# A change to a kernel

A Trainium2 kernel in raw Bass. Each change is traced through the code before it is run; then its result is given, and at the end why.

## The inputs

From the reference program:

~~~python
D_MODEL = 1024
BATCH = 1
SEQ = 512
DEPTH = 2
N_META = 16
BLOCK = 128
EPS = 1e-6
FOX_HEADS = 8
FOX_HEAD_DIM = 64
MLA_HEADS = 8
MLA_Q_RANK = 256
MLA_KV_RANK = 128
MLA_NOPE_DIM = 64
MLA_ROPE_DIM = 32
MLA_V_DIM = 64
ROPE_THETA = 10000.0
SWA_Q_HEADS = 8
SWA_KV_HEADS = 2
SWA_HEAD_DIM = 64
WINDOW = 128
N_BRANCH = 3
BRANCH_WIDTH = FOX_HEADS * FOX_HEAD_DIM
D_FF = 2816
CONV_WIDTH = 3
IN_SPLITS = (FOX_HEADS * FOX_HEAD_DIM, FOX_HEADS * FOX_HEAD_DIM, FOX_HEADS * FOX_HEAD_DIM, FOX_HEADS,
             MLA_Q_RANK, MLA_KV_RANK, MLA_ROPE_DIM,
             SWA_Q_HEADS * SWA_HEAD_DIM, SWA_KV_HEADS * SWA_HEAD_DIM, SWA_KV_HEADS * SWA_HEAD_DIM,
             N_BRANCH * D_MODEL)
IN_WIDTH = sum(IN_SPLITS)
kernel_name = 'hybrid_fox_mla_swa_convffn'
_drawn_inputs = setup_inputs
def setup_inputs(seed: int = 0) -> dict:
    key = jax.random.key(seed)
    ks = jax.random.split(key, 23)
    f32 = jnp.float32
    nrm = lambda k, shape, s: jax.random.normal(k, shape, f32) * s
    gain = lambda k, shape: 1.0 + 0.1 * jax.random.normal(k, shape, f32)
    return {
        'x': nrm(ks[0], (BATCH, SEQ, D_MODEL), 1.0),
        'meta_tokens': nrm(ks[1], (N_META, D_MODEL), 1.0),
        'norm1_g': gain(ks[2], (DEPTH, D_MODEL)),
        'w_in': nrm(ks[3], (DEPTH, D_MODEL, IN_WIDTH), D_MODEL ** -0.5),
        'fox_forget_b': 3.0 + 0.1 * jax.random.normal(ks[4], (DEPTH, FOX_HEADS), f32),
        'fox_q_g': gain(ks[5], (DEPTH, FOX_HEAD_DIM)),
        'fox_k_g': gain(ks[6], (DEPTH, FOX_HEAD_DIM)),
        'mla_q_a_g': gain(ks[7], (DEPTH, MLA_Q_RANK)),
        'mla_w_q_up': nrm(ks[8], (DEPTH, MLA_Q_RANK, MLA_HEADS * (MLA_NOPE_DIM + MLA_ROPE_DIM)), MLA_Q_RANK ** -0.5),
        'mla_kv_a_g': gain(ks[9], (DEPTH, MLA_KV_RANK)),
        'mla_w_kv_up': nrm(ks[10], (DEPTH, MLA_KV_RANK, MLA_HEADS * (MLA_NOPE_DIM + MLA_V_DIM)), MLA_KV_RANK ** -0.5),
        'mla_q_g': gain(ks[11], (DEPTH, MLA_NOPE_DIM + MLA_ROPE_DIM)),
        'mla_k_g': gain(ks[12], (DEPTH, MLA_NOPE_DIM + MLA_ROPE_DIM)),
        'swa_q_g': gain(ks[13], (DEPTH, SWA_HEAD_DIM)),
        'swa_k_g': gain(ks[14], (DEPTH, SWA_HEAD_DIM)),
        'swa_sinks': nrm(ks[15], (DEPTH, SWA_Q_HEADS), 0.5),
        'w_branch': nrm(ks[16], (DEPTH, N_BRANCH, BRANCH_WIDTH, D_MODEL), BRANCH_WIDTH ** -0.5),
        'w_o': nrm(ks[17], (DEPTH, D_MODEL, D_MODEL), D_MODEL ** -0.5),
        'norm2_g': gain(ks[18], (DEPTH, D_MODEL)),
        'ffn_w_up': nrm(ks[19], (DEPTH, D_MODEL, 2 * D_FF), D_MODEL ** -0.5),
        'ffn_conv_w': nrm(ks[20], (DEPTH, CONV_WIDTH, 2 * D_FF), CONV_WIDTH ** -0.5),
        'ffn_conv_b': nrm(ks[21], (DEPTH, 2 * D_FF), 0.02),
        'ffn_w_down': nrm(ks[22], (DEPTH, D_FF, D_MODEL), D_FF ** -0.5),
    }
def setup_inputs(seed=0):
    import zlib
    import numpy as np
    out = dict(_drawn_inputs(seed))
    spreads = {}
    factors = {'fox_forget_b': 31.056,
     'mla_q_a_g': 4.684,
     'mla_kv_a_g': 2.97,
     'mla_q_g': 4.521,
     'mla_k_g': 4.714,
     'swa_q_g': 2.956,
     'swa_k_g': 2.999,
     'swa_sinks': 26.602,
     'ffn_conv_b': 2.684,
     'fox_k_g': 3.095}
    for name, (base, spread) in spreads.items():
        noise = np.random.default_rng([zlib.crc32(name.encode()), seed]).standard_normal(out[name].shape)
        drawn = base * np.exp(spread * noise) if base else spread * noise
        out[name] = jnp.asarray(drawn.astype(out[name].dtype))
    for name, factor in factors.items():
        out[name] = (out[name] * factor).astype(out[name].dtype)
    return out
~~~

## The kernel

This version passes the check below. Parts that the changes do not touch are left out, as marked.

~~~python
import concourse.bass as bass
import numpy as np
from concourse import mybir
F32 = mybir.dt.float32
F32R = mybir.dt.float32r
ALU = mybir.AluOpType
ACT = mybir.ActivationFunctionType
P = 128
D = 1024
DEPTH = 2
SEQ = 512
META = 16
T = META + SEQ
TH = T // 2
TK = T + 2
KD = D // P
HEADS = 8
HD = 64
ROPE = 32
MQ = HD + ROPE
D_FF = 2816
FT = D_FF // P
EPS = 1e-6
NEG = -1.0e30
BIG = 3.0e38
PAIRS = HEADS // 2
KT = SEQ // P
MAX_PLACE = (None, 0, 2, 1)
FOX, MLA, SWA = range(3)
JOBS = [(FOX, p) for p in range(PAIRS)] + [(SWA, p) for p in range(PAIRS)] + [(MLA, p) for p in range(PAIRS)]
FIRST_JOB = {FOX: 0, SWA: PAIRS, MLA: 2 * PAIRS}
SWA_PAIRS = (0, 2, 1, 3)
SWA_HEADS = [2 * p + e for p in SWA_PAIRS for e in range(2)]
BLK = 8
CW = BLK * P
RAW, SPLIT = 2, 3
AHEAD = 2
OT_RING = 6
G_RING = 4
PT_RING = 3
ZERO_FIRST = [0, 2, 4, 6]
ZERO_STEP = 2
OFF = np.cumsum([0, 512, 512, 512, 8, 256, 128, 32, 512, 128, 128])
O_FQ, O_FK, O_FV, O_FF, O_CQ, O_CKV, O_KR, O_SQ, O_SK, O_SV, O_GATE = (int(v) for v in OFF)
PC_N1, PC_N2 = 0, 8
PC_FQ, PC_FK, PC_QA, PC_KVA, PC_MQ, PC_MK, PC_SQ, PC_SK, PC_MKN = 16, 17, 18, 20, 21, 22, 23, 24, 25
GAINS = 26
PC_FB = 26
PC_SINK = 27
PC_SB = 35
PC_CW = 43
PC_CB = PC_CW + 3 * 2 * FT
PC_ALL = PC_CB + 2 * FT
WIDE = 528
SWM = META + 2 * P
CC_ID = 0
CC_ONE = CC_ID + P
CC_PAIR = CC_ONE + P
CC_GF = CC_PAIR + P
CC_ZERO = CC_GF + GAINS
CC_FIRST = CC_ZERO + 1
CC_WIDE = CC_FIRST
CC_SWM = CC_WIDE + WIDE
CC_BAND = CC_SWM + SWM
CC_TRI = CC_BAND + 1
CC_T0 = CC_BAND + 2 * P
ENDS_K, ENDS_Q, TAIL = META + 1, META + 2, 32
CC_ENDS = CC_T0 + SEQ
CC_ALL = CC_ENDS + 2 * 2 * ENDS_Q
FILL_W = 66
CC_CS = CC_ALL
CC_STORED = CC_CS + T
MEAN_OF = {"fq": HD, "fk": HD, "sq": HD, "sk": HD, "cq": 2 * P, "ckv": P, "mq": MQ, "mk": MQ}
NORMED = ("fq", "fk", "sq", "sk", "cq", "ckv", "mq", "mk")
BLOCKS = {"ff": KD, "fq": KD, "fk": KD, "fv": KD, "cq": KD, "ckv": KD, "sq": KD, "sk": KD, "sv": KD,
          "mq": 2, "mk": 1, "mv": 1, "g": KD, "y": PAIRS}
G_STORED_IN_H = {4: 0, 5: 1, 6: 4, 7: 5}
Y_LAST = [4, 5, 6, 7, 0, 1, 2, 3]
STAT_LAG = 2
NORM_LAG = 4
RS_LEAD = 14
BEGIN = [66, 100, 127, 158, 194, 224, 255, 284, 325, 355, 388, 424]
ORDER = 'gF0 fk0 fv0 fq1 gF2 fk1 fq2 fk2 fv1 fv2 fq3 gF1 fk3 sq0 fv3 gF3 sk sq1 sq2 sv gF6 yF1 gF4 sq3 gF5 yF0 cq0 cq1 gF7 yF2 yF4 ckv yF5 yF6 mq1 yF3 mv0 mq0 yF7 gS0 mk0 gS1 mv1 mq2 gS3 gS2 mq3 yS1 mk1 gS5 mq4 yS0 mv2 gS4 mq5 yS2 mk2 gS6 mq6 yS3 gS7 yS4 mq7 yS5 mk3 gM0 gM5 mv3 yS6 yS7 gM6 gM1 gM4 gM2 gM7 gM3'
M_LEAD = 25
M_STEP = 2.0
NT_LEAD = 4
ST_HEAD = 7
PV_LAG = 3
ST_END = 10
ZEROS = 4
ZERO_AT = 17
FIRST_STAT = 1
FIRST_LEAD = 15
FIRST_STEP = 0.7
START = [9, 18, 10, 24, 14, 22, 15]
LAG = {('dve', 'M'): 1, ('act', 'O'): -1, ('pool', 'high'): 1, ('act', 'head copy'): 1, ('dve', 'rope'): 3, ('dve', 'join'): 3, ('act', 'high'): 1, ('act', 'layer stat'): 2, ('pe', 'RS'): -1, ('pool', 'extras2'): -4, ('pool', 'zero low'): -3, ('pe', 'PVM'): -1, ('pe', 'PV'): -1, ('act', 'VE'): -1, ('act', 'RS'): -2, ('pe', 'layer stat'): 3, ('dve', 'rope2'): 3, ('act', 'rope'): -2, ('sp', 'extras'): -3, ('dve', 'MM'): 0, ('dve', 'decay'): -3, ('pool', 'head copy'): 1, ('act', 'PVM'): -2, ('pe', 'M'): 1, ('act', 'decay'): 2, ('dve', 'decay2'): 1, ('act', 'STM'): -1, ('act', 'ST'): -1, ('pool', 'ones'): -3, ('dve', 'turn'): 2, ('pe', 'NT'): 1, ('dve', 'recip'): -2, ('dve', 'heads'): -1, ('pool', 'zero values'): 1, ('dve', 'layer stat'): -2, ('act', 'tanh'): 2, ('pool', 'extras'): -4, ('pe', 'MM'): 1}
NUDGE = {}
LATE = {'sk': 3, 'cq': 8, 'fv': 1, 'fq': 1, 'mq': 1, 'mv': 0, 'fk': 0, 'mk': 2, 'sv': 1, 'ckv': 3, 'sq': 1}
# ... lines 99 to 119 left out
    for window in range(2):
# ... lines 121 to 125 left out
    def factor(n, extra=1.0):
        return -extra / (2.0 * n)
# ... lines 128 to 136 left out
def position_rows():
    out = np.zeros((1 + HEADS, 2, TK), np.float32)
    out[0, 0] = 1.0
    out[0, 1, 0:T] = np.arange(T)
    for h, head in enumerate(SWA_HEADS):
        slope = 2.0 ** -(head + 1)
        out[1 + h, 0, 1:T + 1] = slope * np.arange(T)
        out[1 + h, 1, 1:T + 1] = -slope
    return out
class Signal:
    def __init__(self, nc, name, counts):
        self.sem = nc.alloc_semaphore(name)
        self.name, self.n = name, 0
        self.known = counts[name] if counts else None
        self.marks = {}
    def tick(self, key, by=1):
        self.n += by
        self.marks[key] = self.n
        return by
    def at(self, *key):
        return self.known[key] if self.known else 1
class Tile:
    def __init__(self, kind, m, i):
        self.kind, self.m, self.i = kind, m, i
        self.nk = BLOCKS[kind]
        self.slot = i % 2
        self.freed = None
        self.joint = None
        self.n = None
        self.raw = None
def label(step):
    return " ".join(f"{x.kind}{x.m}" if isinstance(x, Tile) else str(x) for x in step if not isinstance(x, dict))
def mixer_plan():
    tiles, order, start, end = [], [], {}, {}
    def tile(kind, m=0):
        t = Tile(kind, m, len(tiles))
        tiles.append(t)
        return t
    def run(*ts):
        for t in ts:
            for k in range(t.nk):
                order.append((t, k))
# ... lines 179 to 193 left out
        for before, after in zip(mine, mine[1:]):
# ... lines 195 to 197 left out
    def put(i, rank, *step):
        events.append((i, rank, len(events), step))
    def place(step):
        return step + ({"bank": None, "before": []},)
# ... lines 202 to 294 left out
    for engine in ("pe", "dve", "act", "pool", "sp"):
# ... lines 296 to 346 left out
PLAN = weight_plan(mixer_plan()["order"])
CHUNKS = DEPTH * len(PLAN) // BLK
assert len(PLAN) % BLK == 0
def build(nc, W, H, PRM, CST, POS, OUT, SCR, counts):
    plan = mixer_plan()
    tiles, order = plan["tiles"], plan["order"]
    LB = len(PLAN)
    at = [(nc.sbuf_base + 63) // 64 * 64]
    def sb(name, shape, dt=F32, offset=None):
        size = int(np.prod(shape[1:])) * 4
        if offset is None:
            offset = at[0]
            at[0] += (size + 31) // 32 * 32
        return nc.alloc_sbuf_tensor_at(name, shape, dt, offset=offset)
    xh = sb("xh", [P, KD, T], F32R)
    xl = sb("xl", [P, KD, T], F32R)
    raw = sb("raw", [P, RAW, CW])
# ... lines 364 to 390 left out
    gq = sb("gq", [P, T])
# ... lines 392 to 396 left out
    at[0] = act_at
# ... lines 398 to 400 left out
    at[0] = mixer_end
    rawt = sb("rawt", [P, 3, T])
# ... lines 403 to 430 left out
    ps = [nc.alloc_psum_tensor(f"ps{i}", [P, 1024], F32) for i in range(4)]
# ... lines 432 to 437 left out
    CENTRE = 512 - TH
    SLOTS = (2, 3, 0, 1)
    DN_SLOTS = (2, 3, 0, 1, 0, 1, 2, 3)
    def full(slot):
        return ps[slot][:, CENTRE:CENTRE + T]
    def last_bank(m):
        return ps[SLOTS[m // 2]][:, m % 2 * 512:m % 2 * 512 + SEQ]
    def half(slot, j):
        return ps[slot][:, CENTRE + j * TH:CENTRE + (j + 1) * TH]
    signals = []
    def S(name):
        s = Signal(nc, name, counts)
        signals.append(s)
        return s
    s_first = nc.alloc_semaphore("first_constants_loaded")
    s_cst = nc.alloc_semaphore("constants_loaded")
    s_cs = nc.alloc_semaphore("turns_loaded")
    s_prm = nc.alloc_semaphore("params_loaded")
    s_hin = [nc.alloc_semaphore(f"input_loaded{i}") for i in range(KD // 2)]
    s_out = nc.alloc_semaphore("output_stored")
    s_raw = [nc.alloc_semaphore(f"chunk_loaded{i}") for i in range(RAW)]
    s_hi = nc.alloc_semaphore("chunk_high_part")
    s_lo = nc.alloc_semaphore("chunk_split")
    s_start = nc.alloc_semaphore("chunk_started")
    ready_made = S("small_tiles_ready")
    tile_ready = S("tile_ready")
    residual_updated = S("residual_updated")
    residual_squared = S("residual_squared")
    sum_ready = S("sum_squares_ready")
    high_ready = S("high_part_ready")
    low_ready = S("low_part_ready")
    copied = S("tile_copied")
    squared = S("tile_squared")
    squares_joined = S("latent_squares_joined")
    stat_ready = S("statistic_ready")
    guess_ready = S("rsqrt_guess_ready")
    stat_copied = S("statistic_copied")
    layer_scale = S("layer_scale_ready")
    values_scaled = S("values_scaled")
    raw_taken = S("tile_scaled_down")
    query_turned = S("query_turned")
    rope_copied = S("rope_key_copied")
    rope_scaled = S("rope_key_scaled")
    key_filled = S("key_filled")
    gate_taken = S("gate_copied")
    values_tail = S("values_tail_transposed")
    values_ended = S("values_tail_placed")
    stat_taken = S("statistic_taken")
    normed = S("tile_normed")
    logit_taken = S("decay_logit_taken")
    decay_logit = S("decay_logit")
    decay_log1p = S("decay_log1p")
    decay_ready = S("decay_rows_ready")
    rope_squared = S("rope_key_squared")
    rope_stat = S("rope_key_statistic_ready")
    rope_summed = S("rope_key_sum_copied")
# ... lines 494 to 565 left out
    def value_set(br, p):
        return value_sets.index({FOX: f"fv{p}", SWA: f"sv{p % 2}", MLA: f"mv{p}"}[br])
    def last_job(v):
        return max(j for j, (br, p) in enumerate(JOBS) if value_set(br, p) == v)
    def ot_at(j):
        return j % OT_RING
# ... lines 572 to 590 left out
    def two_groups(row, by, n):
        return bass.AP(row.tensor, row.offset, [row.ap[0], [by, 2], [1, n]])
    def rows_of(br, e):
        if br == MLA:
            return slice(0, MQ), slice(0, MQ + 1)
        if e == 0:
            return slice(0, HD + 2), slice(0, MQ + 1)
        return slice(0, P), slice(0, P)
    def head_rows(br, e):
        return slice(0, MQ) if br == MLA else slice(e * HD, (e + 1) * HD)
    def key_tile(br, t):
        if br == SWA:
            q0 = META if t == 0 else P * t - 2
            return P * t, P, q0, min(T - q0, SEQ if t == 0 else 2 * P)
        q0 = max(META, P * t)
        return 1 + P * t, P, q0, T - q0
    ST_ITEMS = [(e, t) for e in range(2) for t in range(KT)]
    def pt_slot(j, e, t):
        return (j * 2 * KT + e * KT + t) % PT_RING
    def pt_before(j, e, t):
        i = j * 2 * KT + e * KT + t - PT_RING
        return None if i < 0 else (i // (2 * KT), *ST_ITEMS[i % (2 * KT)])
# ... lines 613 to 625 left out
    def gate_tile(m):
        br, d = m
        if br == FOX:
            return merged[:, d, :]
        if br == MLA and d in G_STORED_IN_H:
            return h[:, G_STORED_IN_H[d], :]
        i = d if br == SWA else KD + d
        return gsb[:, i % G_RING, :]
    def gate_before(m):
        br, d = m
        if br == FOX or (br == MLA and d in G_STORED_IN_H):
            return None
        i = (d if br == SWA else KD + d) - G_RING
        return (SWA, i) if 0 <= i < KD else None
    def rows_filled(l, i):
        s, key = (zeroed, (0, 0)) if l == 0 and i == 0 else (filled[i], (l,))
        return s.sem, s.at(*key)
    block = nc.Block()
    with block as blk:
        @blk.sync
        def _(sp):
            def load(n):
                if n >= CHUNKS:
                    return
                if n >= RAW:
                    sp.wait_ge(s_lo, n - RAW + 1)
                sp.dma_start(raw[:, n % RAW, :], W[n, :, :]).then_inc(s_raw[n % RAW], 16)
            def advance(l, i):
                n = l * LB + i
                if n % BLK == 0:
                    load(n // BLK + AHEAD + RAW)
# ... lines 657 to 666 left out
            for l in range(DEPTH):
# ... lines 668 to 704 left out
                last = len(JOBS) - 1
                sp.wait_ge(scores_ready.sem, scores_ready.at(l, last, 1, KT - 1))
                if l > 0:
                    sp.wait_ge(spilled.sem, spilled.at(l - 1))
# ... lines 709 to 726 left out
        def _(pool):
            began = {"last": None}
            def settled():
                if began["last"]:
                    sem, n = began["last"]
                    pool.wait_ge(sem, n)
            def chunk_low(c):
                if c >= CHUNKS:
                    return
                pool.wait_ge(s_hi, c + 1)
                settled()
                for a in range(0, CW, CW // 4):
                    part = slice(a, a + CW // 4)
                    ins = nc.gpsimd.tensor_tensor(wl[c % SPLIT][:, part], raw[:, c % RAW, part],
                                                  wh[c % SPLIT][:, part].bitcast(F32), ALU.subtract)
                ins.then_inc(s_lo, 1)
                began["last"] = (s_lo, c + 1)
            def advance(l, i):
                n = l * LB + i
                if n % BLK == 0:
                    chunk_low(n // BLK + AHEAD)
            def fill(t, lo, hi, i, e, c0, c1, value, by=1):
                settled()
                dst = t[lo:hi, i, e, c0:c1:by]
                ins = nc.gpsimd.tensor_copy(dst, unit[lo:hi, value:value + 1].broadcast_to([hi - lo, (c1 - c0 + by - 1) // by]))
                ins.then_inc(pool_step.sem, pool_step.tick(("fill", pool_step.n)))
                began["last"] = (pool_step.sem, pool_step.n)
# ... lines 754 to 757 left out
            def zero(i, n):
                t, lo, hi, e, c0, c1, value, by = fills[n]
                fill(t, lo, hi, i, e, c0, c1, value, by)
            nc.gpsimd.memset(unit[:, 0:1], 0.0)
            nc.gpsimd.memset(unit[:, 1:2], 1.0).then_inc(pool_step.sem, pool_step.tick(("unit",)))
            began["last"] = (pool_step.sem, pool_step.n)
# ... lines 764 to 769 left out
            for l in range(DEPTH):
                n_blocks = 0
                for s in plan["pool"]:
# ... lines 773 to 775 left out
                    elif s[0] == "first zero":
                        if l == 0 and s[1] == 0:
                            for lo, hi, n, value in ((0, P, 0, 0), (HD, HD + 2, 0, 1), (32, 34, 1, 1), (MQ, MQ + 1, 2, 1), (0, 1, 3, 1)):
# ... lines 779 to 781 left out
                                if value == 0:
                                    dst = dst.rearrange("p a b -> p (a b)")
                                nc.gpsimd.tensor_copy(dst, src).then_inc(patterned.sem, patterned.tick((value, n)))
                                began["last"] = (patterned.sem, patterned.at(value, n))
                    elif s[0] == "zero values":
# ... lines 787 to 791 left out
                        began["last"] = (pool_step.sem, pool_step.n)
# ... lines 793 to 797 left out
                            began["last"] = (pool_step.sem, pool_step.n)
                            settled()
                        nc.gpsimd.memset(vt[:, 0:1], 0.0).then_inc(pool_step.sem, pool_step.tick((l, "values")))
                        began["last"] = (pool_step.sem, pool_step.n)
# ... lines 802 to 813 left out
                    elif s[0] == "extras":
                        j = s[1]
                        if j >= 2:
                            pool.wait_ge(scores_ready.sem, scores_ready.at(l, j - 2, 1, KT - 1))
                            fill(xq, 0, 1, j % 2, 1, 0, T, 0)
                            settled()
# ... lines 820 to 835 left out
                            began["last"] = (pool_step.sem, pool_step.n)
# ... lines 837 to 840 left out
                                began["last"] = (pool_step.sem, pool_step.n)
                        settled()
                        pool.sem_inc(extras_placed.sem, extras_placed.tick((l, j)))
                    elif s[0] == "ones":
                        j = s[1]
                        pool.wait_ge(scores_ready.sem, scores_ready.at(l, j - 2, 1, KT - 1))
                        fill(xk, MQ, MQ + 1, j % 2, 1, 0, TK, 1)
                        settled()
# ... lines 849 to 861 left out
                                began["last"] = (query_low.sem, query_low.n)
# ... lines 863 to 872 left out
                                began["last"] = (key_low.sem, key_low.n)
# ... lines 874 to 878 left out
                            began["last"] = (key_low.sem, key_low.n)
# ... lines 880 to 886 left out
                                began["last"] = (latent_ready.sem, latent_ready.n)
# ... lines 888 to 893 left out
                            began["last"] = (latent_ready.sem, latent_ready.n)
# ... lines 895 to 901 left out
                            began["last"] = (query_low.sem, query_low.n)
# ... lines 903 to 911 left out
                                began["last"] = (key_low.sem, key_low.n)
# ... lines 913 to 918 left out
                        began["last"] = (heads_low.sem, heads_low.n)
# ... lines 920 to 922 left out
        def _(act):
            def copy(out, in_):
                return nc.scalar.activation(out, in_, ACT.Copy)
            table = {"now": None}
            def logarithms():
                if table["now"] != "ln":
                    nc.scalar.preload_act_table_set("natural_log_exp_and_others")
                    table["now"] = "ln"
            def follows(ins):
                ins.then_inc(act_step.sem, act_step.tick(("a", act_step.n)))
                act.wait_ge(act_step.sem, act_step.n)
            def guess_root(n, bias):
                follows(nc.scalar.activation(square[:, :], ssum[:, :], ACT.Ln, scale=1.0 / n, bias=bias))
                follows(nc.scalar.activation(rstd[:, :], square[:, :], ACT.Exp, scale=-0.5))
                return nc.scalar.activation(square[:, :], rstd[:, :], ACT.Square)
            def rsqrt_guess(key, slot, n):
                act.wait_ge(stat_ready.sem, stat_ready.at(*key))
                copy(ssum[:, :], full(slot)).then_inc(stat_copied.sem, stat_copied.tick(key))
                act.wait_ge(stat_copied.sem, stat_copied.at(*key))
                return guess_root(n, epsb[:, 0:1])
            act.dma_start(prm[:, :, :], PRM[:, :, :]).then_inc(s_prm, 16)
            logarithms()
            def high_input(l, k):
                nc.scalar.activation(xh[:, k, :], h[:, k, :], ACT.Identity,
                                     scale=prm[:, l, PC_N1 + k:PC_N1 + k + 1]).then_inc(
                    high_ready.sem, high_ready.tick((l, "n1", k)))
# ... lines 949 to 955 left out
            for l in range(DEPTH):
                for s in plan["act"]:
# ... lines 958 to 963 left out
                    elif s[0] == "done":
                        t = s[1]
                        if t.kind in NORMED:
# ... lines 967 to 969 left out
                            if t.kind == "mq":
                                nc.scalar.activation(sq[0:MQ, t.n % 2, :], full(t.slot)[0:MQ, :],
                                                     ACT.Square).then_inc(squared.sem, squared.tick((l, t.i)))
                            else:
                                for before in raw_before[t.i]:
                                    act.wait_ge(raw_taken.sem, raw_taken.at(l, before))
                                copy(rawt[:, t.raw, :], full(t.slot)).then_inc(copied.sem, copied.tick((l, t.i)))
                                nc.scalar.activation(sq[:, t.n % 2, :], full(t.slot),
                                                     ACT.Square).then_inc(squared.sem, squared.tick((l, t.i)))
                        elif t.kind == "ff":
                            act.wait_ge(tile_ready.sem, tile_ready.at(l, t.i))
# ... lines 981 to 1033 left out
                    elif s[0] == "high":
# ... lines 1035 to 1038 left out
                        if j is not None:
                            if j >= 2:
                                act.wait_ge(scores_ready.sem, scores_ready.at(l, j - 2, 1, KT - 1))
                            else:
                                act.wait_ge(*rows_filled(l, j))
                            if l > 0 and j < 2:
                                act.wait_ge(spilled.sem, spilled.at(l - 1))
                        if t.kind in ("fq", "sq", "fk"):
                            act.wait_ge(raw_taken.sem, raw_taken.at(l, t.i))
                            dst, high, a = (xk, key_high, 1) if t.kind == "fk" else (xq, query_high, 0)
                            for e in range(2):
                                own = slice(e * HD, (e + 1) * HD)
                                copy(dst[own, j % 2, e, a:a + T], here[own, :]).then_inc(high.sem, high.tick((l, j, e)))
                            for e in range(2):
                                own, other = slice(e * HD, (e + 1) * HD), slice((1 - e) * HD, (2 - e) * HD)
# ... lines 1054 to 1081 left out
                    elif s[0] == "kfill":
                        j, e = s[1], s[2]
                        i, kv = j % 2, JOBS[j][1] % 2
                        src = slice(kv * HD, (kv + 1) * HD)
                        act.wait_ge(scores_ready.sem, scores_ready.at(l, j - 2, 1, KT - 1))
                        act.wait_ge(key_low.sem, key_low.at(l, "sk"))
                        own, other = slice(e * HD, (e + 1) * HD), slice((1 - e) * HD, (2 - e) * HD)
                        copy(xk[own, i, e, 1:T + 1], skh[src, :].bitcast(F32))
                        copy(yk[own, i, e, 1:T + 1], skh[src, :].bitcast(F32))
                        copy(yk[other, i, e, 1:T + 1], skl[src, :].bitcast(F32)).then_inc(
                            key_filled.sem, key_filled.tick((l, j)))
                    elif s[0] == "head copy":
# ... lines 1094 to 1106 left out
                        copy(rope_sum[:, j * TH:(j + 1) * TH], banks[place["bank"]][:, 0:TH]).then_inc(
                            rope_summed.sem, rope_summed.tick((l, j)))
                    elif s[0] in ("VT", "VE"):
                        t, second, place = s[1], s[2], s[3]
                        n = value_sets.index(f"{t.kind}{t.m}") + second
                        last = s[0] == "VE"
                        ready = values_tail if last else values_transposed
                        act.wait_ge(ready.sem, ready.at(l, n))
                        act.wait_ge(zeroed.sem, zeroed.at(l, "values"))
                        if n >= 2:
                            j = last_job(n - 2)
                            act.wait_ge(product_done.sem, product_done.at(l, j, 1, KT - 1))
                        window = t.kind == "sv"
                        dst = vx[:, n % 2, :, :].rearrange("p t (c f) -> p t c f", f=HD)
                        src = banks[place["bank"]].rearrange("p (t c f) -> p t c f", c=2, f=HD)
                        for e in range(2):
                            c = second if window else e
                            if last:
                                ins = copy(dst[TAIL:TAIL + ENDS_K, KT, 2 * e, :], src[0:ENDS_K, 0, c, :])
                            else:
                                copy(dst[0:ENDS_K, KT, 2 * e, :], src[0:ENDS_K, 0, c, :])
                                ins = copy(dst[:, 0:KT, 2 * e, :], src[:, 0:KT, c, :])
                        if last:
                            ins.then_inc(values_ended.sem, values_ended.tick((l, t.kind, t.m, second)))
                        else:
                            ins.then_inc(values_placed.sem, values_placed.tick((l, t.kind, t.m, second)))
                    elif s[0] == "NT":
                        j, place = s[1], s[2]
                        br, p = JOBS[j]
                        bank = banks[place["bank"]]
                        act.wait_ge(shift_transposed.sem, shift_transposed.at(l, j))
                        for e in range(2):
                            row = 0 if br != MLA and e == 1 else MQ
                            copy(xq[row:row + 1, j % 2, e, META:META + 3 * P], bank[32 * e:32 * e + 1, 0:3 * P])
                            copy(xq[row:row + 1, j % 2, e, META + 3 * P:T],
                                 bank[HD + 32 * e:HD + 32 * e + 1, P:2 * P])
                            ins = copy(xq[row:row + 1, j % 2, e, 0:META], bank[HD + 32 * e:HD + 32 * e + 1, 0:META])
                        ins.then_inc(shift_placed.sem, shift_placed.tick((l, j)))
                    elif s[0] == "STM":
# ... lines 1146 to 1150 left out
                        bank = banks[s[2]["bank"]]
                        src = bank[0:ENDS_K, 0:2 * HD].rearrange("p (e c) -> p e c", c=HD)
                        if br == SWA:
                            for e in range(2):
                                c = PC_SB + 2 * p + e
                                nc.scalar.activation(ptm[0:ENDS_K, e, 0:ENDS_Q], src[:, e, 0:ENDS_Q], ACT.Exp,
                                                     bias=prm[0:ENDS_K, l, c:c + 1])
                        else:
# ... lines 1159 to 1191 left out
                    elif s[0] == "O":
                        j, e = s[1], s[2]
                        act.wait_ge(product_done.sem, product_done.at(l, j, e, KT - 1))
                        own, other = slice(e * HD, (e + 1) * HD), slice((1 - e) * HD, (2 - e) * HD)
                        act.wait_ge(meta_heads_copied.sem, meta_heads_copied.at(l, j))
# ... lines 1197 to 1202 left out
                def square_residual(which, k):
                    act.wait_ge(residual_updated.sem, residual_updated.at(l, which, k))
                    if k >= 2:
                        act.wait_ge(sum_ready.sem, sum_ready.at(l, which, k - 2))
                    nc.scalar.activation(hsq[:, k % 2, :], h[:, k, :], ACT.Square).then_inc(
                        residual_squared.sem, residual_squared.tick((l, which, k)))
# ... lines 1209 to 1242 left out
        def _(pe):
            def weights(n):
                c = n // BLK
                if n % BLK == 0:
                    pe.wait_ge(s_lo, c + 1)
                a = n % BLK * P
                return wh[c % SPLIT][:, a:a + P], wl[c % SPLIT][:, a:a + P]
            def gemm(n, slot, x_hi, x_lo, first, last, skip=0):
                a_hi, a_lo = weights(n)
                parts = [(half(slot, 0)[:, skip:TH], slice(skip, TH)), (half(slot, 1), slice(TH, T))]
                for j, (out, sl) in enumerate(parts):
                    a = nc.tensor.matmul(out, a_hi, x_hi[:, sl], start=first, stop=False)
                    if n % BLK == 0 and j == 0:
                        a.then_inc(s_start, 1)
                    nc.tensor.matmul(out, a_hi, x_lo[:, sl], start=False, stop=False)
                for out, sl in parts:
                    ins = nc.tensor.matmul(out, a_lo, x_hi[:, sl], start=False, stop=last)
                return ins
            def gemm_in_bank(n, out, x_hi, x_lo, first, last):
                a_hi, a_lo = weights(n)
                a = nc.tensor.matmul(out, a_hi, x_hi, start=first, stop=False)
                if n % BLK == 0:
                    a.then_inc(s_start, 1)
                nc.tensor.matmul(out, a_hi, x_lo, start=False, stop=False)
                return nc.tensor.matmul(out, a_lo, x_hi, start=False, stop=last)
            def stat(slot, rhs, lhs, first=True, last=True):
                for j in range(2):
                    ins = nc.tensor.matmul(half(slot, j), lhs, rhs[:, j * TH:(j + 1) * TH], start=first, stop=last)
                return ins
            def bank_free(l, place):
                for name, key in place["before"]:
                    pe.wait_ge(by_name[name].sem, by_name[name].at(l, *key))
            for l in range(DEPTH):
# ... lines 1276 to 1279 left out
                for s in plan["pe"]:
# ... lines 1281 to 1315 left out
                    elif s[0] == "stat":
                        t = s[1]
                        pe.wait_ge(squared.sem, squared.at(l, t.i))
                        if t.kind == "mq":
                            pe.wait_ge(query_turned.sem, query_turned.at(l, t.i))
                        if t.kind == "cq":
                            pe.wait_ge(squares_joined.sem, squares_joined.at(l))
# ... lines 1323 to 1339 left out
                        nc.tensor.matmul(banks[place["bank"]][:, 0:TH], ones[ROPE:HD, :],
                                         krr[ROPE:HD, j * TH:(j + 1) * TH], start=True, stop=True).then_inc(
                            rope_stat.sem, rope_stat.tick((l, j)))
                    elif s[0] in ("VT", "VE"):
# ... lines 1344 to 1356 left out
                        else:
                            a = c0 + SEQ
                            nc.tensor.transpose(bank[0:ENDS_K, 0:P], vt[:, a:a + ENDS_K], ident).then_inc(
                                values_tail.sem, values_tail.tick((l, n)))
                    elif s[0] in ("M", "MM"):
# ... lines 1362 to 1443 left out
                    elif s[0] == "PVM":
# ... lines 1445 to 1448 left out
                        if kind == "sv" and m == 1:
                            m, second = 0, 1
                        pe.wait_ge(values_placed.sem, values_placed.at(l, kind, m, second))
                        pe.wait_ge(values_ended.sem, values_ended.at(l, kind, m, second))
                        pe.wait_ge(meta_probs_ready.sem, meta_probs_ready.at(l, j))
                        bank_free(l, place)
# ... lines 1455 to 1460 left out
                    elif s[0] == "PV":
# ... lines 1462 to 1466 left out
                        if t == 0:
                            kind, m, second = value_sets[v][0:2], int(value_sets[v][2]), 0
                            if kind == "sv" and m == 1:
                                m, second = 0, 1
                            pe.wait_ge(values_placed.sem, values_placed.at(l, kind, m, second))
                            pe.wait_ge(values_ended.sem, values_ended.at(l, kind, m, second))
                            if e == 1:
                                pe.wait_ge(heads_copied.sem, heads_copied.at(l, j, 0))
# ... lines 1475 to 1481 left out
                pe.wait_ge(shift_placed.sem, shift_placed.at(l, len(JOBS) - 1))
                pe.wait_ge(probs_ready.sem, probs_ready.at(l, len(JOBS) - 1, 1, KT - 1))
                pe.wait_ge(heads_copied.sem, heads_copied.at(l, len(JOBS) - 1, 1))
                pe.wait_ge(meta_heads_copied.sem, meta_heads_copied.at(l, len(JOBS) - 1))
# ... lines 1486 to 1550 left out
        def _(dve):
            def high_part(c):
                if c >= CHUNKS:
                    return
                dve.wait_ge(s_raw[c % RAW], 16 * (c // RAW + 1))
                if c >= SPLIT:
                    dve.wait_ge(s_start, c - SPLIT + 2)
                nc.vector.tensor_copy(wh[c % SPLIT][:, :], raw[:, c % RAW, :]).then_inc(s_hi, 1)
            def advance(l, i):
                n = l * LB + i
                if n % BLK == 0 and n > 0:
                    high_part(n // BLK + AHEAD)
            def step(ins, *key):
                ins.then_inc(dve_step.sem, dve_step.tick(key))
                dve.wait_ge(dve_step.sem, dve_step.at(*key))
            def newton(l, name, n, has_eps=False, out=rstd):
                dve.wait_ge(guess_ready.sem, guess_ready.at(l, name))
                if has_eps:
                    ins = nc.vector.tensor_tensor(square[:, :], ssum[:, :], square[:, :], ALU.mult)
                else:
                    ins = nc.vector.scalar_tensor_tensor(out=square[:, :], in0=ssum[:, :], scalar=n * EPS,
                                                         in1=square[:, :], op0=ALU.add, op1=ALU.mult)
                step(ins, l, "newton", name)
                nc.vector.scalar_tensor_tensor(out=out[:, :], in0=square[:, :], scalar=-3.0 * n, in1=rstd[:, :],
                                               op0=ALU.add, op1=ALU.mult).then_inc(
                    normed.sem, normed.tick((l, name)))
                dve.wait_ge(normed.sem, normed.at(l, name))
            def low_input(l, k):
                dve.wait_ge(high_ready.sem, high_ready.at(l, "n1", k))
                nc.vector.scalar_tensor_tensor(out=xl[:, k, :], in0=h[:, k, :], scalar=prm[:, l, PC_N1 + k:PC_N1 + k + 1],
                                               in1=xh[:, k, :].bitcast(F32), op0=ALU.mult, op1=ALU.subtract).then_inc(
                    low_ready.sem, low_ready.tick((l, "n1", k)))
            def low_of_merged(l, d):
                dve.wait_ge(merged_high.sem, merged_high.at(l, d))
                nc.vector.tensor_tensor(ml[:, d, :], merged[:, d, :], mh[:, d, :].bitcast(F32),
                                        ALU.subtract).then_inc(merged_low.sem, merged_low.tick((l, d)))
            def sum_square(l, which, k):
                dve.wait_ge(residual_squared.sem, residual_squared.at(l, which, k))
                squares = merged[:, k, :] if l < 0 else hsq[:, k % 2, :]
                if k == 0:
                    nc.vector.tensor_copy(hsum[:, :], squares).then_inc(
                        sum_ready.sem, sum_ready.tick((l, which, k)))
                else:
                    dve.wait_ge(sum_ready.sem, sum_ready.at(l, which, k - 1))
                    nc.vector.tensor_tensor(hsum[:, :], hsum[:, :], squares, ALU.add).then_inc(
                        sum_ready.sem, sum_ready.tick((l, which, k)))
# ... lines 1597 to 1618 left out
            for k in range(KD):
                low_input(0, k)
                if k == 0:
                    high_part(0)
                    dve.wait_ge(s_hi, 1)
                    nc.vector.tensor_tensor(wl[0][:, :], raw[:, 0, :], wh[0][:, :].bitcast(F32), ALU.subtract).then_inc(
                        s_lo, 1)
                elif k == 3:
# ... lines 1627 to 1639 left out
            for l in range(DEPTH):
                n_blocks = 0
                for s in plan["dve"]:
# ... lines 1643 to 1652 left out
                    elif s[0] == "join":
                        t = s[1]
                        dve.wait_ge(squared.sem, squared.at(l, t.i))
                        nc.vector.tensor_tensor(sq[:, t.n % 2, :], sq[:, 0, :], sq[:, 1, :], ALU.add).then_inc(
                            squares_joined.sem, squares_joined.tick((l,)))
# ... lines 1658 to 1672 left out
                    elif s[0] == "done":
                        t = s[1]
                        src = full(t.slot)
                        if t.kind in ("fv", "sv"):
                            n = value_sets.index(f"{t.kind}{t.m}")
# ... lines 1678 to 1680 left out
                            nc.vector.scalar_tensor_tensor(
                                out=vt[:, 1:T + 1], in0=src, scalar=-0.5 / D, in1=lrstd[:, :],
                                op0=ALU.mult, op1=ALU.mult).then_inc(
                                values_scaled.sem, values_scaled.tick((l, t.kind, t.m)))
                        elif t.kind == "g":
                            dve.wait_ge(tile_ready.sem, tile_ready.at(l, t.i))
                            if t.m[0] == MLA and t.m[1] in G_STORED_IN_H:
                                dve.wait_ge(scores_ready.sem, scores_ready.at(l, len(JOBS) - 2, 1, KT - 1))
                            elif t.m[0] != FOX:
                                before = gate_before(t.m)
                                if before is None:
                                    dve.wait_ge(key_filled.sem, key_filled.at(l, FIRST_JOB[SWA] + 1))
                                else:
                                    dve.wait_ge(gate_used.sem, gate_used.at(l, "sum", *before))
                            nc.vector.scalar_tensor_tensor(
                                out=gate_tile(t.m), in0=src, scalar=-0.5 / D, in1=lrstd[:, :],
                                op0=ALU.mult, op1=ALU.mult).then_inc(gate_taken.sem, gate_taken.tick((l,) + t.m))
                        elif t.kind == "mq":
                            dve.wait_ge(tile_ready.sem, tile_ready.at(l, t.i))
                            main, turned = rawt[:, t.raw, :], rawt[:, (t.raw + 1) % 3, :]
                            for before in raw_before[t.i]:
                                dve.wait_ge(raw_taken.sem, raw_taken.at(l, before))
                            nc.vector.tensor_tensor(turned[HD:MQ, :], src[MQ:P, :], gq[MQ:P, :], ALU.mult)
                            dve.wait_ge(squared.sem, squared.at(l, t.i))
                            nc.vector.tensor_tensor(main[0:MQ, :], src[0:MQ, :], gq[0:MQ, :], ALU.mult).then_inc(
                                query_turned.sem, query_turned.tick((l, t.i)))
                        elif t.kind == "y":
                            br, d = t.m
                            gate = gate_tile(t.m)
                            dve.wait_ge(tile_ready.sem, tile_ready.at(l, t.i))
                            dve.wait_ge(gate_ready.sem, gate_ready.at(l, br, d))
                            nc.vector.scalar_tensor_tensor(out=gate, in0=gate, scalar=1.0, in1=src, op0=ALU.add,
                                                           op1=ALU.mult).then_inc(
                                gate_used.sem, gate_used.tick((l, br, d)))
                            dve.wait_ge(gate_used.sem, gate_used.at(l, br, d))
                            if br != FOX:
                                nc.vector.tensor_tensor(merged[:, d, :], merged[:, d, :], gate, ALU.add).then_inc(
                                    gate_used.sem, gate_used.tick((l, "sum", br, d)))
                                dve.wait_ge(gate_used.sem, gate_used.at(l, "sum", br, d))
                            if br == MLA and d != Y_LAST[0]:
# ... lines 1721 to 1732 left out
                            dve.wait_ge(s_cst, 32)
                        dve.wait_ge(s_cs, 16 * (l + 1))
                        fm, fl = osum[32:32 + HEADS, 0:T], oraw[32:32 + HEADS, 0:T]
                        fs, nld = oraw[0:HEADS, 0:T], osum[0:HEADS, 0:T]
                        dve.wait_ge(decay_log1p.sem, decay_log1p.at(l))
                        step(nc.vector.tensor_tensor(fs, fl, fm, ALU.subtract), l, "decay", 0)
                        step(nc.vector.tensor_tensor_scan(nld, cs[0:HEADS, :], fs, 0.0, ALU.mult, ALU.add),
                             l, "decay", 1)
                        step(nc.vector.tensor_copy(nd[0:HEADS, 0, :], nld), l, "decay", 3)
                        nc.vector.tensor_tensor(nd[0:HEADS, 1, :], nld, nd[0:HEADS, 0, :].bitcast(F32),
                                                ALU.subtract).then_inc(decay_ready.sem, decay_ready.tick((l,)))
                    elif s[0] == "turn":
                        t = s[1]
                        main, turned = rawt[:, t.raw, :], rawt[:, (t.raw + 1) % 3, :]
                        dve.wait_ge(query_turned.sem, query_turned.at(l, t.i))
                        nc.vector.tensor_tensor(main[HD:MQ, :], main[HD:MQ, :], turned[HD:MQ, :], ALU.add).then_inc(
                            dve_step.sem, dve_step.tick((l, "turned", t.m)))
                    elif s[0] == "newton":
                        t = s[1]
                        newton(l, t.i, MEAN_OF[t.kind], has_eps=t.kind not in ("mq", "mk"))
                        low_parts_taken(l, t)
                    elif s[0] == "norm":
                        t, part = s[1], s[2]
                        here = q32[:, t.n % 2, :]
                        src = rawt[:, t.raw, :]
                        done = t.i
                        if t.kind in ("fq", "sq", "fk", "sk"):
                            col = {"fq": PC_FQ, "sq": PC_SQ, "fk": PC_FK, "sk": PC_SK}[t.kind]
                            ins = nc.vector.scalar_tensor_tensor(out=here, in0=src, scalar=gain[:, l, col:col + 1],
                                                                 in1=rstd[:, :], op0=ALU.mult, op1=ALU.mult)
                        elif t.kind == "cq":
                            done = t.joint.i if part == 0 else t.i
                            a = t.joint.raw if part == 0 else t.raw
                            ins = nc.vector.scalar_tensor_tensor(
                                out=q32[:, part, :], in0=rawt[:, a, :],
                                scalar=gain[:, l, PC_QA + part:PC_QA + part + 1],
                                in1=rstd[:, :], op0=ALU.mult, op1=ALU.mult)
                        elif t.kind == "ckv":
                            ins = nc.vector.scalar_tensor_tensor(
                                out=q32[:, 0, :], in0=src, scalar=gain[:, l, PC_KVA:PC_KVA + 1],
                                in1=rstd[:, :], op0=ALU.mult, op1=ALU.mult)
                        elif t.kind == "mq":
                            dve.wait_ge(dve_step.sem, dve_step.at(l, "turned", t.m))
                            ins = nc.vector.tensor_tensor(here[0:MQ, :], src[0:MQ, :], rstd[0:MQ, :], ALU.mult)
                        else:
# ... lines 1778 to 1802 left out
                    elif s[0] in ("M", "MM"):
# ... lines 1804 to 1818 left out
                        else:
# ... lines 1820 to 1832 left out
                            elif part == "4b":
                                dve.wait_ge(max_taken.sem, max_taken.at(l, j, e, "4a"))
                                start = nma[:, e, :]
                            nc.vector.tensor_tensor_reduce(sc, sc, mask, -1.0, start, ALU.add, ALU.min, dst).then_inc(
                                max_taken.sem, max_taken.tick((l, j, e, part)))
                    elif s[0] == "STM":
# ... lines 1839 to 1879 left out
                def residual(which, k, slot, scalar):
                    dve.wait_ge(tile_ready.sem, tile_ready.at(l, which, k))
                    nc.vector.scalar_tensor_tensor(out=h[:, k, :], in0=full(slot), scalar=scalar, in1=h[:, k, :],
                                                   op0=ALU.mult, op1=ALU.add).then_inc(
                        residual_updated.sem, residual_updated.tick((l, which, k)))
                def advance_by(n):
                    for _ in range(n):
                        advance(l, count["n"])
                        count["n"] += 1
# ... lines 1889 to 1901 left out
                for f in range(FT):
                    for side, dst in ((0, cg), (1, cv)):
# ... lines 1904 to 1911 left out
                        dve.wait_ge(tile_ready.sem, tile_ready.at(l, "up", t))
                        nc.vector.tensor_tensor(src[:, skip:T], src[:, skip:T], rstd[:, skip:T], ALU.mult).then_inc(
                            up_scaled.sem, up_scaled.tick((l, t)))
                        dve.wait_ge(conv_scaled.sem, conv_scaled.at(l, t))
# ... lines 1916 to 1918 left out
                        nc.vector.scalar_tensor_tensor(
                            out=dst[:, skip + 2:T], in0=src[:, skip:T - 2], scalar=prm[:, l, cw:cw + 1],
                            in1=dst[:, skip + 2:T], op0=ALU.mult, op1=ALU.add).then_inc(
                            up_freed.sem, up_freed.tick((l, t)))
                    dve.wait_ge(up_freed.sem, up_freed.at(l, 2 * f + 1))
# ... lines 1924 to 1942 left out
def pack_weights(inp):
# ... lines 1944 to 1948 left out
        at = {"fq": O_FQ, "fk": O_FK, "fv": O_FV, "cq": O_CQ, "ckv": O_CKV, "sq": O_SQ, "sk": O_SK, "sv": O_SV}
# ... lines 1950 to 1986 left out
    W = np.zeros((CHUNKS, P, CW), np.float32)
# ... lines 1988 to 1995 left out
    def cols(x, n):
        return x.reshape(n, P).T
# ... lines 1998 to 2019 left out
def kernel(**inputs):
# ... lines 2021 to 2031 left out
    def program(counts):
        nc = bacc.Bacc("TRN2", target_bir_lowering=False, num_devices=1, dynamic_dma_scratch_size=2048)
        args = [nc.dram_tensor(n, a.shape, F32, kind="ExternalInput").ap() for n, a in arrays.items()]
        args.append(nc.dram_tensor("out", (P, KD, SEQ), F32, kind="ExternalOutput").ap())
        args.append(nc.dram_tensor("residual", (P, KD, T), F32, kind="Internal").ap())
        return nc, build(nc, *args, counts)
# ... lines 2038 to 2044 left out
~~~

## The check

Each version is built for the chip and then run in the instruction-level simulator with its race detector on. The run must end, and the outputs must be finite and agree with the reference within bounds. A version can fail by a data race, a semaphore race, a deadlock, NaN or inf, wrong values, a read of memory that it has not written, or a refusal by the build. The simulator fills memory that was never written with NaN and refuses most reads of bytes that still belong to an earlier tile.

## Change 1, to the kernel above

~~~diff
--- before.py
+++ after.py
@@ -475,7 +475,8 @@
     layer_scale = S("layer_scale_ready")
     values_scaled = S("values_scaled")
     raw_taken = S("tile_scaled_down")
-    query_turned = S("query_turned")
+    query_turned = S("query_multiplied")
+    rows_shifted = S("query_turned_rows_shifted")
     rope_copied = S("rope_key_copied")
     rope_scaled = S("rope_key_scaled")
     key_filled = S("key_filled")
@@ -1697,12 +1698,10 @@
                                 op0=ALU.mult, op1=ALU.mult).then_inc(gate_taken.sem, gate_taken.tick((l,) + t.m))
                         elif t.kind == "mq":
                             dve.wait_ge(tile_ready.sem, tile_ready.at(l, t.i))
-                            main, turned = rawt[:, t.raw, :], rawt[:, (t.raw + 1) % 3, :]
                             for before in raw_before[t.i]:
                                 dve.wait_ge(raw_taken.sem, raw_taken.at(l, before))
-                            nc.vector.tensor_tensor(turned[HD:MQ, :], src[MQ:P, :], gq[MQ:P, :], ALU.mult)
                             dve.wait_ge(squared.sem, squared.at(l, t.i))
-                            nc.vector.tensor_tensor(main[0:MQ, :], src[0:MQ, :], gq[0:MQ, :], ALU.mult).then_inc(
+                            nc.vector.tensor_tensor(rawt[:, t.raw, :], src, gq[:, :], ALU.mult).then_inc(
                                 query_turned.sem, query_turned.tick((l, t.i)))
                         elif t.kind == "y":
                             br, d = t.m
@@ -1745,6 +1744,9 @@
                         t = s[1]
                         main, turned = rawt[:, t.raw, :], rawt[:, (t.raw + 1) % 3, :]
                         dve.wait_ge(query_turned.sem, query_turned.at(l, t.i))
+                        nc.vector.tensor_copy(turned[HD:MQ, :], main[MQ:P, :]).then_inc(
+                            rows_shifted.sem, rows_shifted.tick((l, t.i)))
+                        dve.wait_ge(rows_shifted.sem, rows_shifted.at(l, t.i))
                         nc.vector.tensor_tensor(main[HD:MQ, :], main[HD:MQ, :], turned[HD:MQ, :], ALU.add).then_inc(
                             dve_step.sem, dve_step.tick((l, "turned", t.m)))
                     elif s[0] == "newton":
~~~

### Trace

1. The diff, hunk by hunk.
   - Signals: `query_turned` now carries the name `"query_multiplied"`, and `rows_shifted` is one more semaphore.
   - DVE `done` for `mq`: two products (PSUM rows 96:128 into `turned` rows 64:96, PSUM rows 0:96 into `main` rows 0:96) become one product over 128 rows into `rawt[:, t.raw, :]`.
   - DVE `turn`: a copy of `main[MQ:P]` into `turned[HD:MQ]`, an increment and a wait come before the existing add.

2. Names. Does the rename break a lookup? The Python variable stays `query_turned`, so `pe.wait_ge(query_turned.sem, query_turned.at(l, t.i))` still resolves. `counts[name]` comes from a build of the same program. `bank_free` looks up `by_name[name]`; the construction of `by_name` and the lines that fill `before` are left out. No printed line uses the string `"query_turned"` as a key. The new name `"query_turned_rows_shifted"` matches no printed name.

3. Operands of the wide product. `src = full(t.slot)` is `ps[slot][:, 248:776]`, 528 fp32 columns over two banks, and `gq` is `[P, T]`, so shapes are 128 by 528 on both sides. One input lies in PSUM and one in SBUF, within the Trainium skill's PSUM limit of one PSUM tensor input for a VectorE instruction. The output is fp32 in SBUF. The old code read `gq[0:MQ]` and `gq[MQ:P]`, all 128 rows, and the same rows of `src`, so no unwritten row is newly read. `gemm` writes all 128 output rows because `wh[...][:, a:a + P]` has 128 columns.

4. PSUM conflict. ACT squares `full(t.slot)[0:MQ, :]`, quadrants 0 to 2. The old first product could overlap it, touching only quadrant 3. Does the 128-row read now collide? `dve.wait_ge(squared.sem, squared.at(l, t.i))` stands before it, and that increment is attached to the ACT read. PE's write precedes through `tile_ready`. No collision.

5. Release of the PSUM slot. Could PE refill it before row 127 is read? Formerly `query_turned` rose on the second product. Now it rises on the only reader of `src` on DVE, so a waiter on it gets coverage of all 128 rows. The `turn` step reads only SBUF.

6. Ownership of the main slot. With `t.raw = 0`, `main` is slot 0 and `turned` slot 1; with `t.raw = 2`, `turned` wraps to slot 0. The newly written part is rows 96:128 of the main slot. An earlier normal tile filled the slot with ACT's full copy and was read in `norm`; the `raw_before` waits on `raw_taken` still stand before the product. An earlier `mq` using that slot as `turned` touches rows 64:96 only, which the old main product also overwrote. Rows 96:128 add no earlier `mq` reader except `main[MQ:P]` of an earlier owner of the main slot, read in its `turn`, ahead of its `norm`.

7. Lifetime until `turn`. Can another tile overwrite `main[96:128]` first? ACT's copies write all rows and would also destroy `main[0:96]`, which `norm` reads later, so they are held by the same reservation. Another `mq`'s shifted copy writes only rows 64:96. Its wide product writes a main slot, whose rows 0:96 were already written by the old code. No new claimant appears.

8. The delayed write to `turned`. Could slot `(t.raw + 1) % 3` be given away between `done` and `turn`? The old value was written at `done` and read at `turn`, so the slot was reserved across the interval. Earlier readers were waited out at `done`. Later claimants wait on `raw_taken`, which follows `norm`; `norm` waits on `"turned"`. The map that builds `raw_before` is left out, but the interval to protect has shrunk, not grown.

9. Order inside `turn`. The Trainium skill (VectorE) says a same-engine read after write needs a semaphore. Product to copy: `dve.wait_ge(query_turned.sem, ...)`. Copy to add: `dve.wait_ge(rows_shifted.sem, ...)`. Both add inputs start at partition 64, the same quadrant. The copy has one input at 96 and an output at 64, 32 rows each, so it is no two-input cross-quadrant case. Values remain `src[96:128] * gq[96:128]` added to rows 64:96.

10. Counts and progress. `rows_shifted` ticks once per layer for each of eight `mq` tiles, 16 in total, with distinct keys, all from DVE. Its wait directly follows its own increment. The `done` waits keep their order, and neither `raw_taken` nor `squared` depends on the removed early product. No cycle arises. Growth is one semaphore and no SBUF.

11. Weighing. The riskiest access is the late write of `turned` in a shared three-slot ring; the old `turned` lifetime and the `raw_before` waits cover it. The rename against hidden plan strings is a residual risk. The forecast is a pass.

Verdict before the run: it passes the check (chance of passing: 90 in 100).

### Result

The version passed the check.

## Why change 1 passed

A near version failed with a data race:

~~~text
PsumBankConflict: PSUM bank conflict (core 0): Activation READ(ps0) and the earlier DVE READ(ps0) both use PSUM bank 0, partitions 0-31, and nothing orders them: the earlier instruction is DVE instruction #426 and engine Activation is only synchronized with DVE instructions through #425.
Prior Instruction I-22882 : DVE TensorTensor wait:S[tile_scaled_down]>=15 out=[dt.float32@rawt_82_set+528:[[1584, 128], [1, 528]]] in=[dt.float32@ps0_set+248:[[1024, 128], [1, 528]], dt.float32@gq_76_set:[[528, 128], [1, 528]]] op=AluOpType.mult  update:S[query_multiplied]++1
[cut]
~~~

From that version to this one:

~~~diff
--- before.py
+++ after.py
@@ -1121,11 +1121,11 @@
                         dst = vx[:, n % 2, :, :].rearrange("p t (c f) -> p t c f", f=HD)
                         src = banks[place["bank"]].rearrange("p (t c f) -> p t c f", c=2, f=HD)
-                        if window:
-                            src = src[:, :, second:second + 1, :].broadcast_to([P, src.shape[1], 2, HD])
-                        if last:
-                            ins = copy(dst[TAIL:TAIL + ENDS_K, KT, 0:3:2, :], src[0:ENDS_K, 0, :, :])
-                        else:
-                            copy(dst[0:ENDS_K, KT, 0:3:2, :], src[0:ENDS_K, 0, :, :])
-                            ins = copy(dst[:, 0:KT, 0:3:2, :], src[:, 0:KT, :, :])
+                        for e in range(2):
+                            c = second if window else e
+                            if last:
+                                ins = copy(dst[TAIL:TAIL + ENDS_K, KT, 2 * e, :], src[0:ENDS_K, 0, c, :])
+                            else:
+                                copy(dst[0:ENDS_K, KT, 2 * e, :], src[0:ENDS_K, 0, c, :])
+                                ins = copy(dst[:, 0:KT, 2 * e, :], src[:, 0:KT, c, :])
                         if last:
                             ins.then_inc(values_ended.sem, values_ended.tick((l, t.kind, t.m, second)))
@@ -1701,4 +1701,5 @@
                             for before in raw_before[t.i]:
                                 dve.wait_ge(raw_taken.sem, raw_taken.at(l, before))
+                            dve.wait_ge(squared.sem, squared.at(l, t.i))
                             nc.vector.tensor_tensor(rawt[:, t.raw, :], src, gq[:, :], ALU.mult).then_inc(
                                 query_turned.sem, query_turned.tick((l, t.i)))
~~~

The riskiest access is the wide product, which reads `src` on all 128 partitions. ACT reads `full(t.slot)[0:MQ, :]` of the same tile for its square, so both engines touch quadrants 0 to 2 of the same banks. The first removed product read only `src[MQ:P, :]`, partitions 96 to 127, so it could run before `squared`; the second, over rows 0:96, stood behind the wait. The merged product now stands behind `dve.wait_ge(squared.sem, squared.at(l, t.i))`, attached to ACT's square.

The near version lacked that line. Its diff also splits ACT's `VT` and `VE` value copies into one copy per `e`, but that hunk changes no wait, so it cannot order ACT with DVE #426. The message names DVE #426, a multiply of `ps0_set+248` by `gq` over 128 partitions, whose printed wait is `tile_scaled_down`. ACT was synchronized with DVE only through #425, and both read bank 0, partitions 0-31. The Activation instruction is not printed. The only wait that differs orders the product after ACT's `mq` square, and with it the version passed, so the square is the read that conflicted. The message requires order even between two reads, and the Trainium skill (PSUM) states the same rule per bank and quadrant.

The new copy in `turn` stays right through two waits: `query_turned` before it and `rows_shifted` between it and the add. The Trainium skill (VectorE) requires a semaphore for a same-engine read after write.

The trace in hindsight. The forecast was right. Step 4 decided it: partitions 0:96 are quadrants 0 to 2, the old first product used quadrant 3 only, and the `squared` wait precedes the wide read. Recounted: columns 248 to 776, 528 wide, and 8 `mq` tiles over 2 layers giving 16 `rows_shifted` ticks. Steps 6, 7 and 8 rest partly on the unprinted construction of `raw_before` and the unprinted place of the `raw_taken` increment; step 2 rests on the unprinted `by_name` and `before` entries. The pass settles, for the simulator, that the later write of `turned` met no race and that the rename broke no lookup. A chip run of either version was not run.

To carry over. When PSUM reads on different partitions are merged into one wider read, check every quadrant it gains against other engines' reads as well as writes, and place the merged read behind the waits that each of the old parts needed.
